# A change to a kernel

A Trainium2 kernel in raw Bass. Each change is traced through the code before it is run; then its result is given, and at the end why.

## The inputs

From the reference program:

~~~python
D_MODEL = 1024
BATCH = 1
SEQ = 256
DEPTH = 2
GDN_HEADS = D_MODEL // 256
GDN_DK = 128
GDN_DV = 128
GDN_CONV = 4
GDN_CHUNK = 64
MOBA_HEADS = D_MODEL // 128
MOBA_DH = 64
MOBA_BLOCK = 256
MOBA_TOPK = 3
MOBA_QCHUNK = 32
ROPE_DIMS = MOBA_DH // 4
ROPE_THETA = 500000.0
GDN_QK_W = GDN_HEADS * GDN_DK
GDN_V_W = GDN_HEADS * GDN_DV
MOBA_W = MOBA_HEADS * MOBA_DH
D_MIX = GDN_V_W + MOBA_W
IN_SPLITS = (GDN_QK_W, GDN_QK_W, GDN_V_W, GDN_HEADS, GDN_HEADS, GDN_V_W, MOBA_W, MOBA_W, MOBA_W)
N_IN = sum(IN_SPLITS)
D_FF = 256 * ((8 * D_MODEL // 3 + 255) // 256)
FFN_CONV = 3
DEEPNORM_ALPHA = (2 * DEPTH) ** 0.25
DEEPNORM_BETA = (8 * DEPTH) ** -0.25
LN_EPS = 1e-5
NORM_EPS = 1e-6
DEPTH_2 = 1
HEAD_DIM = 64
N_DIFF_HEADS = D_MODEL // 2 // (2 * HEAD_DIM)
DIFF_WIDTH = N_DIFF_HEADS * 2 * HEAD_DIM
N_DIL_HEADS = D_MODEL // 2 // HEAD_DIM
DIL_WIDTH = N_DIL_HEADS * HEAD_DIM
MIX_WIDTH = DIFF_WIDTH + DIL_WIDTH
DIL_PATTERNS = ((128, 1), (512, 4), (2048, 16))
def setup_inputs(seed=0):
    out = dict(first_inputs(seed))
    for name, value in second_inputs(seed + 1).items():
        if name != "x":
            out[name + "_2"] = value
    return out
def setup_inputs(seed=0):
    import zlib
    import numpy as np
    out = dict(_drawn_inputs(seed))
    spreads = {}
    factors = {'gdn_norm_g': 5.669,
     'ffn_conv_b': 5.227,
     'norm1_g_2': 2.776,
     'lam_q2_2': 5.885,
     'lam_k2_2': 4.862,
     'subln_g_2': 4.244,
     'norm2_g_2': 3.745,
     'norm_f_g_2': 2.871}
    for name, (base, spread) in spreads.items():
        noise = np.random.default_rng([zlib.crc32(name.encode()), seed]).standard_normal(out[name].shape)
        drawn = base * np.exp(spread * noise) if base else spread * noise
        out[name] = __import__('jax').numpy.asarray(drawn.astype(out[name].dtype))
    for name, factor in factors.items():
        out[name] = (out[name] * factor).astype(out[name].dtype)
    return out
~~~

## The kernel

This version passes the check below. Parts that the changes do not touch are left out, as marked.

~~~python
import numpy as np
from contextlib import ExitStack
import concourse.bass as bass
from concourse import mybir
F32 = mybir.dt.float32
U32 = mybir.dt.uint32
ACT = mybir.ActivationFunctionType
ALU = mybir.AluOpType
AX = mybir.AxisListType
P = 128
S = 256
T = S // P
D = 1024
KT = D // P
DEPTH = 2
H = 4
DK = 128
CHUNK = 64
FF = 2816
# ... lines 20 to 22 left out
NE, CAP = 16, 32
BUCKETS, BIAS_HEADS = 32, 12
# ... lines 25 to 29 left out
SBUF_FLOATS = 53200
# ... lines 31 to 43 left out
GU_RING = 4
HALF = FF // 2
HT = HALF // P
# ... lines 47 to 49 left out
UP_BANKS = (0, 1, 4, 5)
SECOND_BANKS = (0, 1, 4, 5, 4, 5, 4, 5, 4, 5, 4, 5)
# ... lines 52 to 58 stand in the diff
def constants():
    i = np.arange(P)[:, None]
    j = np.arange(P)[None, :]
    same = (i // CHUNK) == (j // CHUNK)
    neg = lambda ok: np.where(ok, 0.0, NEG)
    token, b = i % CHUNK, np.arange(CHUNK)[None, :]
    parts = {
# ... lines 66 to 83 left out
    for h in range(P // DH):
        for c in range(ROPE_HALF):
            a, b = h * DH + c, h * DH + ROPE_HALF + c
            cos[[a, b]] = np.cos(ang[:, c])
            sin[a], sin[b] = -np.sin(ang[:, c]), np.sin(ang[:, c])
    parts["cos"], parts["sin"] = cos, sin
    jj = np.arange(3 * P)[None, :]
# ... lines 91 to 98 stand in the diff
        cols += a.shape[1]
    return np.ascontiguousarray(np.concatenate([np.asarray(a, np.float32) for a in parts.values()], 1)), at
def bias_tables():
    rel = np.arange(-(S - 1), S + 1)
    n = np.abs(rel)
    half, exact = BUCKETS // 2, BUCKETS // 4
    nf = np.maximum(n, 1).astype(np.float32)
# ... lines 106 to 108 left out
    table = np.zeros((BUCKETS + 1, 2 * S), np.float32)
    table[bucket, np.arange(2 * S)] = 1.0
    table[BUCKETS] = np.where(count > 0, np.log(np.maximum(count, 1)), NEG)
# ... lines 112 to 127 left out
def build(nc, a, out, scratch, CAT):
    ctx = ExitStack()
    with ctx:
        free = SBUF_FLOATS
        arena = ctx.enter_context(nc.sbuf_tensor("arena", [P, free], F32))
        ps = [ctx.enter_context(nc.psum_tensor(f"bank{i}", [P, 512], F32)) for i in range(8)]
        sems = {}
        def sem(name):
            if name not in sems:
                sems[name] = ctx.enter_context(nc.semaphore(name))
            return sems[name]
        def at(l, name, k):
            return l * PER[name] + k
        class Region:
            def __init__(self, lo, hi):
                self.at, self.hi = lo, hi
            def take(self, *dims):
                n = int(np.prod(dims))
                assert self.at + n <= self.hi, (dims, self.at, n, self.hi)
                v = arena[:, self.at:self.at + n]
                self.at += n
                if len(dims) == 2:
                    v = v.rearrange("p (x y) -> p x y", y=dims[1])
                if len(dims) == 3:
                    v = v.rearrange("p (x y z) -> p x y z", y=dims[1], z=dims[2])
                if len(dims) == 4:
                    v = v.rearrange("p (x y z w) -> p x y z w", y=dims[1], z=dims[2], w=dims[3])
                return v
# ... lines 156 to 158 left out
        table = lambda name: const[:, CAT[name][0]:CAT[name][0] + CAT[name][1]]
        ident, ones = table("ident"), table("ones")
        ln_eps, norm_eps, subln_eps = (table("eps")[:, i:i + 1] for i in range(3))
        x = keep.take(T, D)
        xT = keep.take(KT, S)
        mixT = keep.take(KT, S)
# ... lines 165 to 172 left out
        gate_up_ring = Region(ring_at, free).take(GU_RING, 2, FF)
        down_region = Region(ring_at + GU_RING * 2 * FF, free)
        down_ring = [down_region.take(r, D) for _, r in DOWN_CHUNKS]
        after_experts_ring = down_region.at
        def slot(u, n=None):
# ... lines 178 to 213 left out
        att_probs_t = Region(kept_end, free).take(2, 4, S)
        out_square = q_squares.rearrange("p x y -> p (x y)").rearrange("p (x y) -> p x y", y=P)
        feed_forward = Region(kept_end, free)
        hidT = feed_forward.take(FT, S)
        ff_conv = feed_forward.take(3, 2, S)
        a_end = layer_scratch.at
# ... lines 220 to 245 stand in the diff
            v = c_tiny[:, second_tiny_at[0]:second_tiny_at[0] + n]
            second_tiny_at[0] += n
# ... lines 248 to 267 stand in the diff
            sp.dma_start(x[:, 0, :], a["x"][0, 0:P, :]).then_inc(sem("x_in0"), 16)
            sp.sem_inc(sem("rows_used"), ROW_UNITS)
# ... lines 270 to 281 left out
            def stream(l, u, halves, before=None):
                name, value = before or (used(l, u - RING) if u >= RING else used(l - 1, UNITS + u - RING))
                sp.wait_ge(sem(name), value)
                for to_, from_ in halves:
                    sp.dma_start(to_, from_).then_inc(sem(f"slot_in{u % RING}"), 16)
# ... lines 287 to 297 left out
            with sp.Fori(0, DEPTH) as l:
                name, value = used(l - 1, UNITS - RING)
                sp.wait_ge(sem(name), value)
# ... lines 301 to 303 left out
                for u, name in enumerate(UNITS_IN):
# ... lines 305 to 307 left out
                    if u == RING - 1:
                        sp.wait_ge(sem("x_rows"), at(l, "x_rows", 2))
                        c = a["gdn_conv_w"][bass.ds(l, 1)].rearrange("o j (t p) -> (o j t) p", p=P)
                        sp.dma_start(conv_rows[0:48, 0, :], c).then_inc(sem("conv_in"), 16)
                        f = a["ffn_conv_w"][bass.ds(l, 1)].rearrange("o j (t p) -> (o j t) p", p=P)
                        sp.dma_start(conv_rows[0:88, 1, :], f[0:88, :]).then_inc(sem("conv_in"), 16)
                        sp.dma_start(conv_rows[0:44, 2, :], f[88:132, :]).then_inc(sem("conv_in"), 8 * 2)
                        sp.dma_start(conv_rows[44:88, 2, :], a["ffn_conv_b"][bass.ds(l, 1)].rearrange("o (t p) -> (o t) p", p=P)).then_inc(sem("conv_in"), 16)
                        for i in range(2):
                            for to_, name_ in ((dt_bias, "gdn_dt_bias"), (a_log, "gdn_a_log")):
                                sp.dma_start(to_[CHUNK * i:CHUNK * i + CHUNK, :], a[name_][bass.ds(l, 1), i, :].broadcast_to([CHUNK, PAIRS])).then_inc(sem("small_in"), 16)
                        sp.dma_start(norm_gain, a["gdn_norm_g"][bass.ds(l, 1), :].rearrange("o p -> p o")).then_inc(sem("small_in"), 16)
                        sp.dma_start(ln_g, bcast(a["ln1_g"], l, D)).then_inc(sem("ln1_in"), 16)
                        sp.dma_start(ln_b, bcast(a["ln1_b"], l, D)).then_inc(sem("ln1_in"), 16)
                for i in range(2):
                    stream(l, U_OUT + i, rows(a["w_out"], l, 4 * i, 4, U_OUT + i))
                for i in range(11):
# ... lines 325 to 329 left out
                    if i == RING - 1:
                        sp.wait_ge(sem("x_rows"), at(l, "x_rows", 4))
                        sp.dma_start(ln_g, bcast(a["ln2_g"], l, D)).then_inc(sem("ln2_in"), 16)
                        sp.dma_start(ln_b, bcast(a["ln2_b"], l, D)).then_inc(sem("ln2_in"), 16)
# ... lines 334 to 338 left out
                stream(DEPTH, u, columns(a["w_in_2"], 0, c, 512, u), ("projected_2", 2 * (u - RING + 1)) if u >= RING else None)
            for i in range(2):
# ... lines 341 to 350 stand in the diff
                lo = j // D_RING * HALF + c0
# ... lines 352 to 374 stand in the diff
            stream_down(1, range(DOWNS))
            with sp.Fori(2, NE) as e:
                stream_gate_up(e, range(KT))
                stream_down(e, range(DOWNS))
            for t in range(T):
                sp.wait_ge(sem("final_rows"), t + 1)
                sp.dma_start(out[0, t * P:(t + 1) * P, :], x[:, t, :]).then_inc(sem("stored"), 16)
            sp.wait_ge(sem("stored"), 16 * T)
        @block.gpsimd
        def _(pool):
# ... lines 385 to 392 left out
            pool.dma_start(scratch.rearrange("h (p n) -> h p n", p=P), distance_bias[0:BIAS_HEADS, :].unsqueeze(1).broadcast_to([BIAS_HEADS, P, 2 * S])).then_inc(sem("bias_out"), 16)
            with pool.Fori(0, DEPTH) as l:
# ... lines 395 to 399 left out
                nc.gpsimd.tensor_tensor(att_q, att_q, q_swapped, ALU.add).then_inc(sem("q_rotated"), 1)
                pool.wait_ge(sem("rows_used"), l * ROW_UNITS + (ROW_UNITS + 1))
                pool.sem_inc(sem("gain_free"), 1)
                pool.dma_start(gain, a["norm1_g_2"].broadcast_to([P, D])).then_inc(sem("gain_in1"), 16)
            pool.wait_ge(sem("bias_out"), 16)
            for h in range(BIAS_HEADS):
                v = scratch[h:h + 1, P - 1:P - 1 + P * (2 * S - 1)].rearrange("o (p n) -> (o p) n", p=P)[:, 0:3 * P]
                pool.dma_start(bias12[:, h, :], v).then_inc(sem("bias_back"), 16)
            pool.dma_start(subln_gain, a["subln_g_2"].broadcast_to([P, P])).then_inc(sem("second_small_in"), 16)
# ... lines 409 to 414 stand in the diff
            pool.dma_start(gain, a["norm_f_g_2"].broadcast_to([P, D])).then_inc(sem("gain_in3"), 16)
        LAYER_PAIRS = [("causal", n) for n in range(4)]
# ... lines 417 to 430 left out
        def out_read(l, pairs, pi):
            kind = pairs[pi][0]
            done = sum(1 for k_, _ in pairs[:pi + 1] if k_ == kind)
            return (sem("diff_read"), done) if kind == "diff" else (sem("attended_read"), at(l, "attended_read", done))
        @block.tensor
        def _(pe):
            mm, tr = nc.tensor.matmul, nc.tensor.transpose
            def unit_in(l, u):
                r = u % RING
                halves = 1 if r == 0 else 0
                own = 0 if l is DEPTH else halves
                pe.wait_ge(sem(f"slot_in{r}"), l * (UNITS // RING * 32 - 16 * halves) + 32 * (u // RING + 1) - 16 * own)
# ... lines 443 to 460 left out
            def tokens(u, t, bank, half=None):
                w = slot(u, 512)
                for k in range(KT) if half is None else range(KT // 2 * half, KT // 2 * (half + 1)):
                    last = mm(ps[bank][:, :], xT[:, k, t * P:(t + 1) * P], w[:, k, :], start=(k == 0), stop=(k == KT - 1))
                return last
            def rows_product(l, lhsT, u0, tiles, ready, between=None, k_first=0):
                split = len(tiles) - 2
                done, K = 0, sum(tiles)
# ... lines 469 to 672 left out
                        pe.wait_ge(sem("squares"), at(l, "squares", 1))
# ... lines 674 to 836 left out
            def second_fill(i):
# ... lines 838 to 843 left out
                if i >= 16:
                    diff_mix_half(2 * (i - 16))
# ... lines 846 to 905 stand in the diff
                        last = tr(ps[HID_BANKS[b]][:, (m % 2) * P:(m % 2 + 1) * P], hidden[:, m, :], ident)
                    last.then_inc(sem("expert_hidden_transposed"), 1)
                for j in range(DOWNS):
                    half, b = j // D_RING, j % D_RING
                    c0, n = DOWN_CHUNKS[b]
                    if half == 0:
                        pe.wait_ge(sem("expert_hidden_copied"), e * 3 + c0 // 512 + 1)
                    pe.wait_ge(sem(f"d_in{b}"), e * 32 + 16 * (half + 1))
                    for r in range(n):
                        for q in range(4):
# ... lines 916 to 927 stand in the diff
        def _(act):
            f = nc.scalar.activation
            def copy_x1T(l, n):
                act.wait_ge(sem("x1_transposed"), at(l, "x1_transposed", 2 * n + 2))
                f(xT[:, 4:8, P:2 * P], ps[7][:, :].rearrange("p (x y) -> p x y", y=P), ACT.Copy).then_inc(sem("x1_copied"), 1)
            def attention(l, pairs, at_step={}):
                n = 2 * len(pairs)
                for i in range(n + 5):
# ... lines 936 to 944 left out
                    if 2 <= i < n + 2:
# ... lines 946 to 953 left out
                        f(PT[:, b // 2 % 2, 0:w:kts, (b % 2) * P:(b % 2 + 1) * P],
                          ps[transposed_bank(kind, b)][:, 0:w * P].rearrange("p (x y) -> p x y", y=P)[:, ::kts, :], ACT.Copy).then_inc(sem("probs_copied"), 1)
# ... lines 956 to 962 left out
            with act.Fori(0, DEPTH) as l:
# ... lines 964 to 971 left out
                def silu(i):
                    act.wait_ge(sem("convolved"), at(l, "convolved", i + 1))
                    v = qkv[:, CONV_CHANNELS[i]:CONV_CHANNELS[i] + 2, :]
                    if i in (2, 3):
                        to_ = v
                    else:
                        by_block = (key_blocks if i < 2 else value_blocks).rearrange("p (c g) i b -> p g i c b", g=PAIRS)
                        to_, v = by_block[:, i % 2], v.rearrange("p i (c b) -> p i c b", b=CHUNK)
# ... lines 980 to 1020 left out
                f(q_squares, qkv[:, 0:4, :], ACT.Square).then_inc(sem("squares"), 1)
# ... lines 1022 to 1068 left out
                def layer_norm_root(n, t):
                    act.wait_ge(sem("norm_stats"), at(l, "norm_stats", 2 * n + t + 1))
                    f(inv_std[:, t, :], mean_var[:, t, 1:2], ACT.Sqrt, bias=ln_eps).then_inc(sem("norm_root"), 1)
# ... lines 1072 to 1075 left out
                for j in range(FT + 1):
                    if j < FT:
# ... lines 1078 to 1080 left out
                        for gv in range(2):
                            c = gv * FT + j
                            last = f(ff_conv[:, j % 3, gv, :], ps[UP_BANKS[j % 4]][:, gv * S:(gv + 1) * S], ACT.Identity,
                                     scale=conv_w[:, 136 + c:137 + c], bias=conv_w[:, 180 + c:181 + c])
# ... lines 1085 to 1093 left out
                f(inv_rms[:, 0:1], sum_sq[:, 0:1], ACT.Sqrt, scale=1.0 / D, bias=norm_eps).then_inc(sem("first_rms_root"), 1)
                layer_norm_root(1, 1)
            L = DEPTH
            def rms(n, t):
                if n == 0:
                    act.wait_ge(sem("x_rows"), at(L, "x_rows", t + 1))
                elif n == 1:
# ... lines 1101 to 1108 stand in the diff
            copy_x1T(L, 0)
            def copy_projected(n):
# ... lines 1111 to 1114 left out
                f(d_, ps[SECOND_BANKS[n]][:, :], ACT.Copy).then_inc(sem("projected_2_read"), 1)
            act.wait_ge(sem("lambda_dots"), 1)
            f(lambda_parts[:, 2:4], lambda_parts[:, 0:2], ACT.Exp).then_inc(sem("lambda_exps"), 1)
            for n in range(4):
                copy_projected(n)
            def diff_roots():
                act.wait_ge(sem("diff_sums"), 1)
                f(lambda_parts, lambda_parts, ACT.Sqrt, scale=1.0 / P, bias=subln_eps).then_inc(sem("diff_root"), 1)
            def diff_mixed(t):
                act.wait_ge(sem("diff_transposed"), t + 1)
# ... lines 1125 to 1145 stand in the diff
                    f(expert_gate[0:64, c0:c0 + n], ps[b][0:64, 0:n], ACT.Silu).then_inc(sem("expert_silu"), 1)
                for b, (c0, n) in enumerate(PIECES):
# ... lines 1148 to 1153 stand in the diff
                last.then_inc(sem("expert_out"), 1)
            for t in range(T):
                rms(2, t)
        @block.vector
        def _(v):
            w = nc.vector
            def attention(l, pairs, at_step={}):
                n = 2 * len(pairs)
                for i in range(n + 5):
                    if i in at_step:
                        at_step[i]()
                    if i < n:
# ... lines 1166 to 1171 left out
                        for m in range(2):
                            if kind == "causal":
                                bias = table("causal")
                            else:
                                bias = bias12[:, pr if kind == "diff" else H + 2 * pr + m, :]
                            w.scalar_tensor_tensor(E[:, i % 4, m, 0:n_], ps[score_banks(kind, i)[m]][:, 0:n_], DH ** -0.5, bias[:, P - P * t:P - P * t + n_], ALU.mult, ALU.add)
                        v.drain()
                        w.tensor_reduce(neg_max[:, i % 4, :], E[:, i % 4, :, 0:n_], AX.X, ALU.max, negate=True).then_inc(sem("scores_biased"), 1)
# ... lines 1180 to 1251 left out
            with v.Fori(0, DEPTH) as l:
# ... lines 1253 to 1409 left out
                def partial(m):
                    v.wait_ge(sem("mix_partial"), at(l, "mix_partial", m + 1))
                    xs = x[:, m // 2, (m % 2) * 512:(m % 2 + 1) * 512]
                    w.scalar_tensor_tensor(xs, xs, ALPHA, ps[m % 2][:, :], ALU.mult, ALU.add).then_inc(sem("partial_added"), 1)
# ... lines 1414 to 1434 left out
            def rms(n, t, dst, done):
# ... lines 1436 to 1438 left out
                w.reciprocal(inv_rms[:, t:t + 1], inv_rms[:, t:t + 1])
                v.drain()
                w.scalar_tensor_tensor(dst[:, t, :], x[:, t, :], inv_rms[:, t:t + 1], gain, ALU.mult, ALU.mult).then_inc(sem(done), 1)
            L = DEPTH
# ... lines 1443 to 1449 stand in the diff
            v.drain()
            for n in range(2):
                last = w.tensor_reduce(lambda_parts[:, n:n + 1], lambda_vectors[:, 2 * n, :], AX.X, ALU.add)
# ... lines 1453 to 1458 left out
            v.wait_ge(sem("bias_back"), 16 * BIAS_HEADS)
            diff_sq = lambda_parts
            def diff_sums():
                squares = qaT.rearrange("p x y -> p (x y)")
# ... lines 1463 to 1466 left out
                w.tensor_reduce(diff_sq, squares.rearrange("p (a n) -> p a n", n=P), AX.X, ALU.add).then_inc(sem("diff_sums"), 1)
            def diff_scaled():
# ... lines 1469 to 1471 left out
                for t in range(T):
                    for h in range(H):
                        o_ = diff_out[:, t, h * P:(h + 1) * P]
                        last = w.scalar_tensor_tensor(o_, o_, diff_sq[:, 4 * t + h:4 * t + h + 1], subln_gain, ALU.mult, ALU.mult)
# ... lines 1476 to 1478 left out
                xs = x[:, m // 2, (m % 2) * 512:(m % 2 + 1) * 512]
                w.tensor_add(xs, xs, ps[4 + m % 2][:, :]).then_inc(sem("partial_added"), 1)
# ... lines 1481 to 1487 stand in the diff
                    v.wait_ge(sem("rows_used"), (DEPTH + 1) * ROW_UNITS + 2)
                for nh in range(2):
# ... lines 1490 to 1540 stand in the diff
                        m = 2 if odd == 0 or b < 2 else 1
                        if b < 2:
                            blocks = lambda y: y.rearrange("p (s n r) -> p r s n", n=P, r=2)[:, odd, :, :]
                        else:
# ... lines 1545 to 1550 stand in the diff
                last.then_inc(sem("expert_out"), 1)
                for t in range(T):
                    v.wait_ge(sem("expert_placed"), e * T + t + 1)
                    for nh in range(2):
# ... lines 1555 to 1563 stand in the diff
_INS = ["x", "w_in", "gdn_conv_w", "gdn_a_log", "gdn_dt_bias", "gdn_norm_g", "w_out", "ln1_g", "ln1_b", "w_up",
        "ffn_conv_w", "ffn_conv_b", "w_down", "ln2_g", "ln2_b", "norm1_g_2", "w_in_2", "lam_q1_2", "lam_k1_2",
        "lam_q2_2", "lam_k2_2", "subln_g_2", "w_out_2", "rel_bias_2", "norm2_g_2", "w_router_2", "w_gate_2",
        "w_up_2", "w_down_2", "norm_f_g_2"]
def kernel(**inputs):
    import concourse.bacc as bacc
    from concourse.bass_utils import run_bass_kernel_spmd
    nc = bacc.Bacc("TRN2", target_bir_lowering=False, num_devices=1)
# ... lines 1572 to 1577 stand in the diff
            v = np.ascontiguousarray(v.reshape(DEPTH, PAIRS, 2).transpose(0, 2, 1))
        arrays[name] = v.reshape(1, -1) if v.ndim == 1 else v
    a = {name: nc.dram_tensor("in_" + name, v.shape, mybir.dt.from_np(v.dtype), kind="ExternalInput").ap() for name, v in arrays.items()}
    out = nc.dram_tensor("out", (1, S, D), F32, kind="ExternalOutput").ap()
    scratch = nc.dram_tensor("bias_rows", (BIAS_HEADS, P * 2 * S), F32, kind="Internal").ap()
# ... lines 1583 to 1585 left out
~~~

## The check

Each version is built for the chip and then run in the instruction-level simulator with its race detector on. The run must end, and the outputs must be finite and agree with the reference within bounds. A version can fail by a data race, a semaphore race, a deadlock, NaN or inf, wrong values, a read of memory that it has not written, or a refusal by the build. The simulator fills memory that was never written with NaN and refuses most reads of bytes that still belong to an earlier tile.

## Change 1, to the kernel above

~~~diff
--- before.py
+++ after.py
@@ -52,7 +52,7 @@
 SECOND_FILL = {**{i: range(3 * i, 3 * i + 3) for i in range(8)}, 8: (24,), 9: (25,), 10: (26, 27), 11: (28, 29), 12: (30, 31)}
 SECOND_READS = {1: 4, 2: 5, 3: 6, 5: 7, 6: 8, 7: 9, 10: 10, 12: 11}
 AHEAD = 3
-XE_BANKS, FIRST = (3, 4, 6, 7), 4 * CAP
+EXTRA = GU_RING
 ROWS_BANKS = (2, 3, 6, 7)
 H2_BANKS = (0, 1, 4, 5)
 HID_BANKS, OUT_BANKS = (3, 4, 6), (6, 7, 3, 4)
@@ -91,8 +91,7 @@
     parts["causal"] = neg(jj <= i + P)
     parts["tok_row"] = np.broadcast_to(np.arange(S)[None, :], (P, S))
     parts["tok_col"] = np.concatenate([i, i + P], 1)
-    own = (np.arange(NE)[:, None] == (np.arange(NE * CAP) // CAP)[None, :]) * 1.0
-    parts["own"] = np.concatenate([own, np.zeros((P - NE, NE * CAP))])
+    parts["slot"] = np.broadcast_to((np.arange(P) % CAP)[None, :], (P, P))
     at, cols = {}, 0
     for name, a in parts.items():
         at[name] = (cols, a.shape[1])
@@ -220,26 +219,27 @@
         second_scratch = Region(after_experts_ring, free)
         normed_rows = second_scratch.take(T, D)
         gain = second_scratch.take(D)
-        chosen_x_t = second_scratch.take(KT, NE * CAP)
-        one_hot = second_scratch.take(T, NE * CAP)
         c_tiny = second_scratch.take(320)
-        c_end = second_scratch.at
+        bias12_at = second_scratch.at
+        out_quarters = second_scratch.take(D)
+        gate_up_extra = second_scratch.take(2, FF)
         second_attention = Region(after_ring, after_experts_ring)
         qaT, kaT, qdT, kdT = (second_attention.take(4, S) for _ in range(4))
         va, vd = second_attention.take(T, 512), second_attention.take(T, 512)
         scores_2 = second_attention.take(4, 2, S)
         probs_t_2 = second_attention.take(2, 4, S)
-        bias12 = Region(after_experts_ring + T * D + D, free).take(BIAS_HEADS, 3 * P)
+        bias12 = Region(bias12_at, free).take(BIAS_HEADS, 3 * P)
         diff_out = second_attention.take(T, 512)
-        bias_scratch = Region(max(c_end, a_end), free)
+        bias_scratch = Region(a_end, free)
         distance_bias, bucket_table, bucket_bias = bias_scratch.take(2 * S), bias_scratch.take(2 * S), bias_scratch.take(BIAS_HEADS)
         mix_flat = mixT.rearrange("p x y -> p (x y)")
         expert_gate = mix_flat[:, 0:HALF]
         expert_x = xT.rearrange("p x y -> p (x y)")[:, 0:KT * CAP].rearrange("p (k s) -> p k s", s=CAP)
         placing = xT.rearrange("p x y -> p (x y)")[:, 256:512]
         hidden_t = xT.rearrange("p x y -> p (x y)")[:, 512:512 + (HT + 1) * 64].rearrange("p (k s) -> p k s", s=64)
-        out_quarters = normed_rows.rearrange("p x y -> p (x y)")[:, D:2 * D]
-        hidden = normed_rows.rearrange("p x y -> p (x y)")[:, 0:6 * P].rearrange("p (m n) -> p m n", n=P)
+        hidden = xT.rearrange("p x y -> p (x y)")[:, 1280:1280 + 6 * P].rearrange("p (m n) -> p m n", n=P)
+        gathered = mix_flat[:, HALF:HALF + 256]
+        one_hot = mix_flat[:, HALF + 256:HALF + 512].rearrange("p (t n) -> p t n", n=P)
         second_tiny_at = [0]
         def second_tiny(*dims):
             n = int(np.prod(dims))
@@ -248,20 +248,17 @@
             assert second_tiny_at[0] <= 320
             return v if len(dims) == 1 else v.rearrange("p (x y) -> p x y", y=dims[1])
         router_w = second_tiny(KT, NE)
-        topidx = second_tiny(CAP)[0:NE, :].bitcast(U32)
+        router_gain = second_tiny(KT)
         sum_sq, inv_rms = second_tiny(T), second_tiny(T)
         neg_lambda = second_tiny(1)
         subln_gain = Region(second_attention.at, after_experts_ring).take(P)
         lambda_vectors = Region(second_attention.at + P, after_experts_ring).take(4, DH)
         lambda_parts = Region(second_attention.at + P + 256, after_experts_ring).take(8)
-        router, rmax, rsum = second_tiny(T, NE), second_tiny(T), second_tiny(T)
-        affT = one_hot.rearrange("p x y -> p (x y)")[0:NE, 0:S]
-        affW = one_hot.rearrange("p x y -> p (x y)")[0:NE, S:2 * S]
-        topv = chosen_x_t.rearrange("p x y -> p (x y)")[0:NE, 0:CAP]
-        topf = chosen_x_t.rearrange("p x y -> p (x y)")[0:NE, 64:64 + CAP]
-        spread = chosen_x_t.rearrange("p x y -> p (x y)")[0:NE, 512:1024]
-        rep = chosen_x_t.rearrange("p x y -> p (x y)")[0:NE, 1024:1280]
-        places, affinity = second_tiny(NE), second_tiny(NE)
+        router, rmax, rsum = second_tiny(T, NE + 1), second_tiny(T), second_tiny(T)
+        slots, chosen_pair, places = second_tiny(T, NE + 1), second_tiny(T, 2), second_tiny(2)
+        topv = second_tiny(8)[0:NE, :]
+        routing = xT.rearrange("p x y -> p (x y)")[0:NE, 1280:2048].rearrange("p (x y) -> p x y", y=S)
+        affT, affW, taken = (routing[:, i, :] for i in range(3))
         block = ctx.enter_context(nc.Block())
         @block.sync
         def _(sp):
@@ -341,10 +338,11 @@
                 stream(DEPTH, 6 + i, rows(a["w_out_2"], 0, 4 * (1 - i), 4, 6 + i), ("projected_2", 2 * (3 + i)))
             sp.sem_inc(sem("gate_up_free"), GU_RING)
             sp.sem_inc(sem("down_free"), D_RING)
-            def gate_up(e, k):
+            def gate_up(e, k, slot_):
+                to_ = gate_up_extra if slot_ == EXTRA else gate_up_ring[:, slot_]
                 for n, w in enumerate(("w_gate_2", "w_up_2")):
-                    sp.dma_start(gate_up_ring[:, k % GU_RING, n, :], a[w][0, bass.ds(e, 1), k * P:(k + 1) * P, :].rearrange("o p n -> (o p) n")
-                                 ).then_inc(sem(f"gu_in{k % GU_RING}"), 16)
+                    sp.dma_start(to_[:, n, :], a[w][0, bass.ds(e, 1), k * P:(k + 1) * P, :].rearrange("o p n -> (o p) n")
+                                 ).then_inc(sem(f"gu_in{slot_}"), 16)
             def down(e, j):
                 b = j % D_RING
                 c0, r = DOWN_CHUNKS[b]
@@ -352,23 +350,26 @@
                 sp.dma_start(down_ring[b].rearrange("p r n -> p (r n)"), a["w_down_2"][0, bass.ds(e, 1), lo:lo + r * P, :].rearrange("o (p r) n -> (o p) (r n)", p=P)
                              ).then_inc(sem(f"d_in{b}"), 16)
             sp.wait_ge(sem("projected_2"), 12)
-            gate_up(0, 0)
+            gate_up(0, 0, 0)
             sp.wait_ge(sem("attended"), at(DEPTH, "attended", 8))
-            gate_up(0, 3)
+            gate_up(0, 3, 3)
+            gate_up(0, 4, EXTRA)
             for k in range(D_RING):
                 down(0, k)
             sp.wait_ge(sem("rows_used"), (DEPTH + 1) * ROW_UNITS + 2)
-            gate_up(0, 1)
-            gate_up(0, 2)
+            gate_up(0, 1, 1)
+            gate_up(0, 2, 2)
             def stream_gate_up(e, ks):
                 for k in ks:
                     sp.wait_ge(sem("gate_up_free"), e * KT + k + 1)
-                    gate_up(e, k)
+                    gate_up(e, k, (k + GU_RING - 1) % GU_RING)
             def stream_down(e, ks):
                 for k in ks:
                     sp.wait_ge(sem("down_free"), e * DOWNS + k + 1)
                     down(e, k)
-            stream_gate_up(0, range(GU_RING, KT))
+            for k in range(GU_RING + 1, KT):
+                sp.wait_ge(sem("gate_up_free"), k)
+                gate_up(0, k, (k - 1) % GU_RING)
             stream_gate_up(1, range(0, 2))
             stream_down(0, range(D_RING, DOWNS))
             stream_gate_up(1, range(2, KT))
@@ -409,6 +410,7 @@
             for n, name in enumerate(("lam_q1_2", "lam_k1_2", "lam_q2_2", "lam_k2_2")):
                 pool.dma_start(lambda_vectors[:, n, :], a[name].broadcast_to([P, DH])).then_inc(sem("second_small_in"), 16)
             pool.dma_start(router_w, a["w_router_2"][0].rearrange("(k p) e -> p k e", p=P)).then_inc(sem("second_small_in"), 16)
+            pool.dma_start(router_gain, a["norm2_columns"]).then_inc(sem("second_small_in"), 16)
             pool.wait_ge(sem("h1_rows"), DEPTH + 1)
             pool.dma_start(gain, a["norm2_g_2"].broadcast_to([P, D])).then_inc(sem("gain_in2"), 16)
             pool.wait_ge(sem("h2_rows"), T)
@@ -846,60 +848,74 @@
                     diff_mix_half(2 * (i - 16) + 1)
             pe.wait_ge(sem("projected_2_read"), 3)
             attention(L, SECOND_PAIRS, {i: lambda i=i: second_fill(i) for i in range(20)})
+            def rows_transposed(t):
+                pe.wait_ge(sem("second_rows"), t + 1)
+                for kh in range(2):
+                    for k in range(4):
+                        last = tr(ps[H2_BANKS[2 * t + kh]][:, k * P:(k + 1) * P], x[:, t, (4 * kh + k) * P:(4 * kh + k + 1) * P], ident)
+                    last.then_inc(sem("h2_transposed"), 1)
+            def logits(t):
+                pe.wait_ge(sem("h2_copied"), 2 * t + 2)
+                for k in range(KT):
+                    last = mm(ps[2 + t][:, 0:NE], xT[:, k, t * P:(t + 1) * P], router_w[:, k, :], start=(k == 0), stop=(k == KT - 1))
+                last.then_inc(sem("logits"), 1)
             unit_in(L, 6)
             for t in range(T):
                 for k in range(4):
                     if t == 0:
                         pe.wait_ge(sem("attended_read"), at(L, "attended_read", k + 1))
+                    elif k == 1:
+                        rows_transposed(0)
+                    elif k == 3:
+                        logits(0)
                     for nh in range(2):
                         last = mm(ps[ROWS_BANKS[2 * t + nh]][:, :], mixT[:, 4 + k, t * P:(t + 1) * P], slot(6, 1024)[:, k, nh * 512:(nh + 1) * 512], start=(k == 0), stop=(k == 3))
                 last.then_inc(sem("rows_used" if t else "rows_t0"), 2 if t else 1)
+            rows_transposed(1)
+            logits(1)
             for t in range(T):
-                pe.wait_ge(sem("h2_rows"), t + 1)
-                for kh in range(2):
-                    for k in range(4):
-                        last = tr(ps[H2_BANKS[2 * t + kh]][:, k * P:(k + 1) * P], normed_rows[:, t, (4 * kh + k) * P:(4 * kh + k + 1) * P], ident)
-                    last.then_inc(sem("h2_transposed"), 1)
-                pe.wait_ge(sem("h2_copied"), 2 * t + 2)
-                for k in range(KT):
-                    last = mm(ps[2 + t][:, 0:NE], xT[:, k, t * P:(t + 1) * P], router_w[:, k, :], start=(k == 0), stop=(k == KT - 1))
-                last.then_inc(sem("logits"), 1)
-            pe.wait_ge(sem("affinities"), 1)
+                pe.wait_ge(sem("affinities"), t + 1)
+                tr(ps[6][0:NE, t * P:(t + 1) * P], router[:, t, 0:NE], ident).then_inc(sem("affinities_transposed"), 1)
+            pe.wait_ge(sem("chosen"), 1)
             for t in range(T):
-                last = tr(ps[3][0:NE, t * P:(t + 1) * P], router[:, t, :], ident)
-            last.then_inc(sem("affinities_transposed"), 1)
-            pe.wait_ge(sem("chosen"), 1)
-            mm(ps[6][:, :], ones[0:NE, :], spread, start=True, stop=True)
-            mm(ps[7][:, 0:NE], rep[:, 0:P], ident[0:NE, 0:NE], start=True, stop=True)
-            mm(ps[7][:, NE:2 * NE], rep[:, P:2 * P], ident[0:NE, 0:NE], start=True, stop=True).then_inc(sem("choice_spread"), 1)
-            pe.wait_ge(sem("one_hot"), 1)
-            for k in range(KT):
+                last = tr(ps[7][:, NE * t:NE * t + NE], affW[:, t * P:(t + 1) * P], ident[0:NE, 0:NE])
+            last.then_inc(sem("slots_transposed"), 1)
+            def rows_gathered(done):
+                pe.wait_ge(sem("one_hot"), done)
                 for t in range(T):
-                    last = mm(ps[4 + k // 4][:, (k % 4) * P:(k % 4 + 1) * P], normed_rows[:, t, k * P:(k + 1) * P], one_hot[:, t, 0:FIRST], start=(t == 0), stop=(t == T - 1))
-                if k % 4 == 3:
-                    last.then_inc(sem("chosen_tokens"), 1)
-            def other_experts_tokens():
-                pe.wait_ge(sem("chosen_tokens_copied"), 2)
-                for k in range(KT):
-                    if k >= 4:
-                        pe.wait_ge(sem("chosen_tokens_copied"), 2 + k - 3)
-                    for t in range(T):
-                        last = mm(ps[XE_BANKS[k % 4]][:, 0:NE * CAP - FIRST], normed_rows[:, t, k * P:(k + 1) * P], one_hot[:, t, FIRST:NE * CAP], start=(t == 0), stop=(t == T - 1))
-                    last.then_inc(sem("chosen_tokens"), 1)
-            def expert(e, between=None):
+                    for q in range(4):
+                        last = mm(ps[7][32 * q:32 * q + 32, 0:256], one_hot[:, t, 32 * q:32 * q + 32], normed_rows[:, t, 256 * q:256 * q + 256], start=(t == 0), stop=(t == T - 1))
+                last.then_inc(sem("rows_gathered"), 1)
+                for t in range(T):
+                    last = mm(ps[2][:, 400:402], one_hot[:, t, :], chosen_pair[:, t, :], start=(t == 0), stop=(t == T - 1))
+                last.then_inc(sem("places_found"), 1)
+            def gathered_transposed(done):
+                pe.wait_ge(sem("gathered_copied"), done)
+                for h in range(2):
+                    last = tr(ps[7][:, 256 + h * P:256 + (h + 1) * P], gathered[:, h * P:(h + 1) * P], ident)
+                last.then_inc(sem("gathered_transposed"), 1)
+            pe.wait_ge(sem("h2_rows"), T)
+            rows_gathered(1)
+            gathered_transposed(1)
+            def expert(e, first=False):
                 pe.wait_ge(sem("expert_tokens"), e + 1)
                 for k in range(KT):
-                    if k == GU_RING and between:
-                        between()
-                    s_ = k % GU_RING
-                    pe.wait_ge(sem(f"gu_in{s_}"), e * (KT // GU_RING * 32) + 32 * (k // GU_RING + 1))
+                    if first and k == EXTRA:
+                        s_, weights = EXTRA, gate_up_extra
+                        pe.wait_ge(sem(f"gu_in{EXTRA}"), 32)
+                    elif first:
+                        n = k if k < EXTRA else k - 1
+                        s_, weights = n % GU_RING, gate_up_ring[:, n % GU_RING]
+                        pe.wait_ge(sem(f"gu_in{s_}"), 32 * (n // GU_RING + 1))
+                    else:
+                        n = k + GU_RING - 1
+                        s_, weights = n % GU_RING, gate_up_ring[:, n % GU_RING]
+                        pe.wait_ge(sem(f"gu_in{s_}"), e * (KT // GU_RING * 32) + 32 * (n // GU_RING))
                     for b, (c0, n) in enumerate(PIECES):
                         for q in range(4):
                             c = (q % 2) * HALF + c0
-                            last = mm(ps[b][32 * q:32 * q + 32, 0:n], expert_x[:, k, :], gate_up_ring[:, s_, q // 2, c:c + n], start=(k == 0), stop=(k == KT - 1))
+                            last = mm(ps[b][32 * q:32 * q + 32, 0:n], expert_x[:, k, :], weights[:, q // 2, c:c + n], start=(k == 0), stop=(k == KT - 1))
                     last.then_inc(sem("gate_up_free"), 1)
-                if between:
-                    pe.wait_ge(sem("chosen_tokens_copied"), 2 + KT)
                 for b, (c0, n) in enumerate(PIECES):
                     pe.wait_ge(sem("expert_hidden"), e * 3 + b + 1)
                     for m in (2 * b, 2 * b + 1):
@@ -916,12 +932,17 @@
                             last = mm(ps[5][32 * q:32 * q + 32, 0:256], hidden_t[:, c0 // P + r, 32 * half:32 * half + 32], down_ring[b][:, r, 256 * q:256 * q + 256],
                                       start=(j == 0 and r == 0), stop=(j == DOWNS - 1 and r == n - 1))
                     last.then_inc(sem("down_free"), 1)
+                    if j == 1:
+                        rows_gathered(e + 2)
+                    if j == 4:
+                        gathered_transposed(e + 2)
+                pe.wait_ge(sem("placing_ready"), e + 1)
                 pe.wait_ge(sem("expert_out"), 2 * e + 2)
                 for t in range(T):
                     for nh in range(2):
                         last = mm(ps[OUT_BANKS[2 * t + nh]][:, :], placing[:, t * P:(t + 1) * P], out_quarters[:, nh * 512:(nh + 1) * 512], start=True, stop=True)
                     last.then_inc(sem("expert_placed"), 1)
-            expert(0, other_experts_tokens)
+            expert(0, True)
             with pe.Fori(1, NE) as e:
                 expert(e)
         @block.scalar
@@ -1101,8 +1122,10 @@
                     act.wait_ge(sem("second_rows"), t + 1)
                 else:
                     act.wait_ge(sem("expert_added"), NE * T - T + t + 1)
-                squares = (xT if (n, t) == (1, 0) else mixT).rearrange("p x y -> p (x y)")[:, 0:D]
-                f(squares, x[:, t, :], ACT.Square, accum_out=sum_sq[:, t:t + 1])
+                f(normed_rows[:, t, :], x[:, t, :], ACT.Square, accum_out=sum_sq[:, t:t + 1])
+                if n == 1:
+                    act.wait_ge(sem("h2_transposed"), 2 * t + 1)
+                    f(xT[:, 0:4, t * P:(t + 1) * P], ps[H2_BANKS[2 * t]][:, :].rearrange("p (x y) -> p x y", y=P), ACT.Copy).then_inc(sem("h2_copied"), 1)
                 act.drain()
                 f(inv_rms[:, t:t + 1], sum_sq[:, t:t + 1], ACT.Sqrt, scale=1.0 / D, bias=norm_eps).then_inc(sem("rms_root"), 1 if n else 2)
             rms(0, 1)
@@ -1125,21 +1148,15 @@
                 f(mixT[:, 0:4, t * P:(t + 1) * P], ps[4 + t][:, :].rearrange("p (x y) -> p x y", y=P), ACT.Copy).then_inc(sem("diff_mixed"), 1)
             attention(L, SECOND_PAIRS, {i: lambda n=n: copy_projected(n) for i, n in SECOND_READS.items()}
                       | {13: diff_roots, 15: lambda: diff_mixed(0), 16: lambda: diff_mixed(1)})
+            def copy_gathered(done):
+                act.wait_ge(sem("rows_gathered"), done)
+                f(gathered, ps[7][:, 0:256], ACT.Copy).then_inc(sem("gathered_copied"), 1)
             for t in range(T):
                 rms(1, t)
-                for kh in range(2):
-                    act.wait_ge(sem("h2_transposed"), 2 * t + kh + 1)
-                    f(xT[:, 4 * kh:4 * kh + 4, t * P:(t + 1) * P], ps[H2_BANKS[2 * t + kh]][:, :].rearrange("p (x y) -> p x y", y=P), ACT.Copy).then_inc(sem("h2_copied"), 1)
-            act.wait_ge(sem("router_rows"), 1)
             for t in range(T):
-                last = f(router[:, t, :], router[:, t, :], ACT.Exp, bias=rmax[:, t:t + 1], accum_out=rsum[:, t:t + 1])
-            last.then_inc(sem("router_exps"), 1)
-            for i in range(2):
-                act.wait_ge(sem("chosen_tokens"), i + 1)
-                f(chosen_x_t[:, 4 * i:4 * i + 4, 0:FIRST], ps[4 + i][:, :].rearrange("p (x y) -> p x y", y=P), ACT.Copy).then_inc(sem("chosen_tokens_copied"), 1)
-            for k in range(KT):
-                act.wait_ge(sem("chosen_tokens"), 2 + k + 1)
-                f(chosen_x_t[:, k, FIRST:NE * CAP], ps[XE_BANKS[k % 4]][:, 0:NE * CAP - FIRST], ACT.Copy).then_inc(sem("chosen_tokens_copied"), 1)
+                act.wait_ge(sem("router_bias"), t + 1)
+                f(router[:, t, 0:NE], ps[2 + t][:, 0:NE], ACT.Exp, scale=inv_rms[:, t:t + 1], bias=rmax[:, t:t + 1], accum_out=rsum[:, t:t + 1]).then_inc(sem("router_exps"), 1)
+            copy_gathered(1)
             with act.Fori(0, NE) as e:
                 for b, (c0, n) in enumerate(PIECES):
                     act.wait_ge(sem("gate_up_free"), GU_RING + e * KT + KT)
@@ -1148,6 +1165,7 @@
                     act.wait_ge(sem("expert_hidden_transposed"), e * 3 + b + 1)
                     last = f(hidden_t[:, 4 * b:4 * b + 4, :], ps[HID_BANKS[b]][:, 0:S].rearrange("p (x y) -> p x y", y=64), ACT.Copy)
                     last.then_inc(sem("expert_hidden_copied"), 1)
+                copy_gathered(e + 2)
                 act.wait_ge(sem("down_free"), e * DOWNS + DOWNS + D_RING)
                 for q in range(2):
                     last = f(out_quarters[32 * q:32 * q + 32, 256 * q:256 * q + 256], ps[5][32 * q:32 * q + 32, 0:256], ACT.Copy)
@@ -1443,7 +1461,11 @@
             copy_x0T(at(L, "x0_transposed", 2))
             rms(0, 1, normed_rows, "h1_rows")
             copy_x1T(L, 0)
-            v.wait_ge(sem("second_small_in"), 96)
+            v.wait_ge(sem("second_small_in"), 112)
+            w.tensor_mul(router_w, router_w, router_gain.unsqueeze(2).broadcast_to([P, KT, NE]))
+            w.memset(slots[:, :, NE:NE + 1], -1.0)
+            w.memset(router[:, :, NE:NE + 1], 0.0)
+            w.tensor_copy(chosen_pair[:, :, 0], table("tok_col"))
             for n in range(2):
                 w.tensor_mul(lambda_vectors[:, 2 * n, :], lambda_vectors[:, 2 * n, :], lambda_vectors[:, 2 * n + 1, :])
             w.tensor_scalar(subln_gain, subln_gain, 1.0 - LAMBDA_INIT, None, ALU.mult)
@@ -1481,7 +1503,7 @@
             attention(L, SECOND_PAIRS, {13: diff_sums, 15: diff_scaled, 17: lambda: diff_partial(0), 18: lambda: diff_partial(1),
                                         19: lambda: diff_partial(2), 20: lambda: diff_partial(3)})
             v.drain()
-            for t in range(T):
+            def second_rows(t):
                 if t == 0:
                     v.wait_ge(sem("rows_t0"), at(L, "rows_t0", 1))
                 else:
@@ -1490,51 +1512,66 @@
                     xs = x[:, t, nh * 512:(nh + 1) * 512]
                     last = w.tensor_add(xs, xs, ps[ROWS_BANKS[2 * t + nh]][:, :])
                 last.then_inc(sem("second_rows"), 1)
-                v.drain()
+                v.wait_ge(sem("h2_transposed"), 2 * t + 2)
+                w.tensor_copy(xT[:, 4:8, t * P:(t + 1) * P], ps[H2_BANKS[2 * t + 1]][:, :].rearrange("p (x y) -> p x y", y=P)).then_inc(sem("h2_copied"), 1)
                 rms(1, t, normed_rows, "h2_rows")
+            def router_bias(t):
+                v.wait_ge(sem("logits"), t + 1)
+                w.tensor_reduce(rmax[:, t:t + 1], ps[2 + t][:, 0:NE], AX.X, ALU.max, negate=True)
+                v.drain()
+                w.tensor_mul(rmax[:, t:t + 1], rmax[:, t:t + 1], inv_rms[:, t:t + 1]).then_inc(sem("router_bias"), 1)
+            def affinities(t):
+                v.wait_ge(sem("router_exps"), t + 1)
+                w.reciprocal(rsum[:, t:t + 1], rsum[:, t:t + 1])
+                v.drain()
+                w.tensor_scalar(router[:, t, 0:NE], router[:, t, 0:NE], rsum[:, t:t + 1], None, ALU.mult).then_inc(sem("affinities"), 1)
+            second_rows(0)
+            router_bias(0)
+            second_rows(1)
+            router_bias(1)
+            affinities(0)
+            affinities(1)
             for t in range(T):
-                v.wait_ge(sem("logits"), t + 1)
-                lg = ps[2 + t][:, 0:NE]
-                w.tensor_copy(router[:, t, :], lg)
-                w.tensor_reduce(rmax[:, t:t + 1], lg, AX.X, ALU.max, negate=True)
-            v.drain().then_inc(sem("router_rows"), 1)
-            v.wait_ge(sem("router_exps"), 1)
-            w.reciprocal(rsum, rsum)
-            v.drain()
-            w.tensor_mul(router, router, rsum.unsqueeze(2).broadcast_to([P, T, NE])).then_inc(sem("affinities"), 1)
-            v.wait_ge(sem("affinities_transposed"), 1)
-            w.tensor_copy(affT, ps[3][0:NE, 0:S])
+                v.wait_ge(sem("affinities_transposed"), t + 1)
+                w.tensor_copy(affT[:, t * P:(t + 1) * P], ps[6][0:NE, t * P:(t + 1) * P])
             v.drain()
             for r in range(CAP // 8):
                 cur = affT if r % 2 == 0 else affW
                 nxt = affW if r % 2 == 0 else affT
-                w.max(topv[:, 8 * r:8 * r + 8], cur)
-                v.drain()
-                w.max_index(topidx[:, 8 * r:8 * r + 8], topv[:, 8 * r:8 * r + 8], cur)
-                w.match_replace(nxt, topv[:, 8 * r:8 * r + 8], cur, -1.0)
-                v.drain()
-            w.tensor_copy(topf, topidx)
+                w.max(topv, cur)
+                v.drain()
+                w.match_replace(nxt, topv, cur, -1.0)
+                v.drain()
+            w.tensor_scalar(taken, affT, 0.0, None, ALU.is_lt)
             v.drain()
-            w.tensor_mul(spread.rearrange("p (e s) -> p e s", s=CAP), topf.unsqueeze(1).broadcast_to([NE, NE, CAP]), table("own")[0:NE, :].rearrange("p (e s) -> p e s", s=CAP))
-            w.tensor_copy(rep[:, 0:P].rearrange("p (q s) -> p q s", s=CAP), topf.unsqueeze(1).broadcast_to([NE, 4, CAP]))
-            w.tensor_copy(rep[:, P:2 * P].rearrange("p (q s) -> p q s", s=CAP), topv.unsqueeze(1).broadcast_to([NE, 4, CAP]))
+            w.tensor_tensor_scan(affW, taken, taken, 0.0, ALU.add, ALU.max)
+            v.drain()
+            w.tensor_mul(affW, affW, taken)
             v.drain().then_inc(sem("chosen"), 1)
-            v.wait_ge(sem("choice_spread"), 1)
-            for t in range(T):
-                last = w.tensor_scalar(one_hot[:, t, :], ps[6][:, :], table("tok_col")[:, t:t + 1], None, ALU.is_equal)
-            last.then_inc(sem("one_hot"), 1)
-            w.tensor_copy(places, ps[7][:, 0:NE])
-            w.tensor_copy(affinity, ps[7][:, NE:2 * NE])
+            v.wait_ge(sem("slots_transposed"), 1)
+            w.tensor_scalar(slots[:, :, 0:NE], ps[7][:, 0:T * NE].rearrange("p (t n) -> p t n", n=NE), -1.0, None, ALU.add)
             v.drain()
-            def expert(e, first=False):
-                v.wait_ge(sem("chosen_tokens_copied"), 2 if first else 2 + KT)
-                w.tensor_copy(expert_x, chosen_x_t[:, :, bass.ds(e * CAP, CAP)])
-                w.tensor_scalar(placing, table("tok_row"), places[:, bass.ds(e, 1)], affinity[:, bass.ds(e, 1)], ALU.is_equal, ALU.mult)
-                v.drain().then_inc(sem("expert_tokens"), 1)
-                if first:
-                    v.wait_ge(sem("chosen_tokens"), 2 + KT)
-                    w.memset(hidden[64:P, 5, :], 0.0)
-                    w.memset(out_quarters, 0.0)
+            def one_hot_rows(e):
+                w.tensor_copy(chosen_pair[:, :, 1:2], router[:, :, bass.ds(e, 1)])
+                for t in range(T):
+                    last = w.tensor_scalar(one_hot[:, t, :], table("slot"), slots[:, t, bass.ds(e, 1)], None, ALU.is_equal)
+                last.then_inc(sem("one_hot"), 1)
+            def tokens(done):
+                v.wait_ge(sem("places_found"), done)
+                w.tensor_copy(places, ps[2][:, 400:402])
+                v.wait_ge(sem("gathered_transposed"), done)
+                w.tensor_copy(expert_x.rearrange("p (q h) s -> p h q s", h=2), ps[7][:, 256:512].rearrange("p (h q s) -> p h q s", q=4, s=CAP)).then_inc(sem("expert_tokens"), 1)
+            def placing_ready():
+                v.drain()
+                w.tensor_scalar(placing, table("tok_row"), places[:, 0:1], places[:, 1:2], ALU.is_equal, ALU.mult).then_inc(sem("placing_ready"), 1)
+            one_hot_rows(0)
+            tokens(1)
+            placing_ready()
+            w.memset(hidden[64:P, 5, :], 0.0)
+            w.memset(out_quarters, 0.0)
+            v.drain()
+            def expert(e):
+                one_hot_rows(e + 1)
                 for b, (c0, n) in enumerate(PIECES):
                     v.wait_ge(sem("expert_silu"), e * 3 + b + 1)
                     for odd in range(2):
@@ -1545,6 +1582,7 @@
                             blocks = lambda y: y.rearrange("p (n r) -> p r n", r=3)[:, odd::2, :]
                         last = w.tensor_mul(hidden[64 * odd:64 * odd + 64, 2 * b:2 * b + m, :], blocks(expert_gate[0:64, c0:c0 + n]), blocks(ps[b][64:P, 0:n]))
                     last.then_inc(sem("expert_hidden"), 1)
+                tokens(e + 2)
                 v.wait_ge(sem("down_free"), e * DOWNS + DOWNS + D_RING)
                 for q in (2, 3):
                     last = w.tensor_copy(out_quarters[32 * q:32 * q + 32, 256 * q:256 * q + 256], ps[5][32 * q:32 * q + 32, 0:256])
@@ -1555,9 +1593,8 @@
                         xs = x[:, t, nh * 512:(nh + 1) * 512]
                         last = w.tensor_add(xs, xs, ps[OUT_BANKS[2 * t + nh]][:, :])
                     last.then_inc(sem("expert_added"), 1)
-                v.drain()
-            expert(0, True)
-            with v.Fori(1, NE) as e:
+                placing_ready()
+            with v.Fori(0, NE) as e:
                 expert(e)
             for t in range(T):
                 rms(2, t, x, "final_rows")
@@ -1572,6 +1609,7 @@
     consts, cat = constants()
     table, takes = bias_tables()
     arrays = {"consts": consts, "bias_table": table, "takes": takes}
+    arrays["norm2_columns"] = np.ascontiguousarray(np.asarray(inputs["norm2_g_2"]).reshape(KT, P).T)
     for name in _INS:
         v = np.ascontiguousarray(inputs[name])
         if name in ("gdn_dt_bias", "gdn_a_log"):
~~~

### Trace

1. The hunks, in order.
- Constants: `XE_BANKS, FIRST` become `EXTRA = 4`; table `own` becomes `slot`.
- Layout: `chosen_x_t` goes. `out_quarters` and `gate_up_extra` are taken after `c_tiny`; `bias12` starts there too; `bias_scratch` starts at `a_end`; `hidden` moves into `xT`; `gathered` and `one_hot` go into `mixT`.
- Tiny tiles: `router_gain`, `slots`, `chosen_pair`, `places`; `affT`, `affW`, `taken` in `xT[1280:2048]`.
- SP: slot numbering, `gu_in4`, waits on `gate_up_free`.
- Pool: one more DMA on `second_small_in`.
- PE: transposes raw `x` (banks 0, 1, 4, 5), logits (banks 2, 3), affinities (bank 6), gathers (banks 7, 2).
- ACT: squares go into `normed_rows`; scaled Exp from PSUM; `copy_gathered`.
- DVE: scan-based slots, `tokens`, `placing_ready`.
- Host: `norm2_columns`.

2. Space. `ring_at` and `DOWN_CHUNKS` are left out, so no total can be formed. After `after_experts_ring` the old region held 2048+1024+4096+1024+320 = 8512 floats. The new one holds 2048+1024+320+1024+5632 = 10048. `c_tiny` use is 128+8+2+2+1+34+2+2+34+4+2+8 = 227, under 320.

3. Does `gate_up_extra` overwrite `bias12` while it is read? Relative to `bias12_at`, `bias12` covers 0..4608 and the extra slot covers 1024..6656. SP issues `gate_up(0, 4, EXTRA)` after `sp.wait_ge(sem("attended"), at(DEPTH, "attended", 8))`. The bias is read by DVE's score step, which precedes the probabilities that PE's output matmuls consume. The increments of `attended` and `SECOND_PAIRS` are left out; if the count names the last dilated pair, the data chain orders it.

4. When does `bias12` get written? Pool loads it after its layer loop and `bias_out`; it now sits 320 floats higher, clear of `c_tiny`. Its overlap with the first layers' scratch depends on offsets left out.

5. Gate/up ring. `gate_up_free` starts at 4; after PE finishes global step g it is 5+g. Expert 0 uses slots 0,1,2,3,E,0,1,2. For k=5 SP waits for 5 (step 0 done, slot 0); k=6 waits 6 (slot 1); k=7 waits 7 (slot 2). Expert 1, k=0: slot 3, wait 9, meaning step 4 is done; slot 3 was last read at step 3. For k=1: slot 0, wait 10, step 5 done, which read slot 0. For k=4: slot 3, wait 13, step 8 done, which read slot 3. Expert 15, k=7: slot 2, wait 128, step 123 = (15, 3), slot 2. Each load follows its last reader.

6. `gu_in` counts. After expert 0: slots 0..2 hold 64, slot 3 holds 32. Expert 1, k=0: n=3, wait 64+0 = 64 on slot 3, the second load. k=1: n=4, wait 96, third load of slot 0. k=4: n=7, wait 96 on slot 3. k=5: n=8, wait 128. Expert 2, k=0: wait 128 on slot 3, the fourth load. The counts match. `second_small_in` has subln, four lambdas, router and gain: 7×16 = 112.

7. Squares now land in `normed_rows[:, t]`. For `rms(0, 1)`, DVE's write of tile 1 follows the root, which follows `act.drain()`. For n=1 likewise, assuming the left-out wait in DVE's `rms` is on `rms_root`. For n=2 the last reader is `rows_gathered(17)` in expert 15, before `expert_placed` and `expert_added`. Ordered.

8. `h2_copied` now has two writers. ACT increments after `h2_transposed` ≥ 2t+1, DVE after ≥ 2t+2. `logits(0)` waits for 2. Tile 1's increments need `rows_transposed(1)`, which PE issues after `logits(0)`, and the t=1 rows matmuls. So 2 can only be met by both tile-0 copies, and 4 needs all four. No ambiguity remains. Deadlock: DVE's `second_rows(0)` needs `rows_t0`, incremented before PE reaches t=1, k=1. The chain advances.

9. PSUM during the second rows. Tile 0 uses banks 2, 3; tile 1 accumulates in 6, 7. `logits(0)` writes bank 2 after `second_rows` 1, so DVE's adds are complete. `logits(1)` writes bank 3, after `second_rows` 2. `rows_transposed(1)` writes banks 4, 5, last read by `diff_partial`, earlier on DVE. DVE reduces bank 2, then ACT reads it after `router_bias`. Both are serial.

10. Bank 6, the affinity transposes. PE runs `pe.wait_ge(sem("affinities"), t + 1)` then `tr(ps[6][0:NE, t * P:(t + 1) * P], ...)` with `then_inc(sem("affinities_transposed"), 1)` per tile. DVE runs `affinities(0)`, `affinities(1)`, then `v.wait_ge(sem("affinities_transposed"), t + 1)` and `w.tensor_copy(affT[...], ps[6][0:NE, t * P:(t + 1) * P])`. Is the t=0 copy ordered against the t=1 transpose? The copy waits only for count 1. The second transpose waits for `affinities` 2, which DVE increments just before it reaches that copy. Neither waits on the other. The copy reads bank 6, partitions 0..15, columns 0..127; the transpose writes bank 6, partitions 0..15, columns 128..255. The Trainium skill, "PSUM — Partial Sum Buffer", states that two engines on the same bank and quadrant collide even at disjoint columns. The old code incremented once after both transposes. This pair is unordered, and both become ready on the same event.

11. Bank 7 in the gather. `rows_gathered(1)` follows `one_hot`, issued after DVE's read of bank 7 for `slots` and a drain. The four groups sit in separate quadrants. ACT copies columns 0..255; PE's transposes wait on `gathered_copied`. DVE reads columns 256..511 after `gathered_transposed`. The placing matmul into bank 7 waits on `expert_out` 2e+2, whose DVE half comes after `tokens(e + 2)`. The next gather follows gate/up and `expert_hidden`, after DVE's adds. Closed.

12. Bank 2, columns 400..401. Written at j=1, after `expert_hidden` 3, so DVE has read the pieces. DVE's `places` copy precedes the `expert_tokens` increment that releases the next gate/up into bank 2.

13. `xT` aliases. ACT's copies into `xT` follow the projections. `routing` is written after `logits(1)`. `hidden` shares those bytes; its memset follows `tokens(1)`, after PE read `affW`. `one_hot_rows(e + 1)` follows `tokens(e + 1)`, which waited on `places_found`. `placing_ready` follows `expert_placed`.

14. Values. The scan gives max(state+taken, taken), a running count; times `taken`, minus 1, gives slots 0..31 or −1. Four replace rounds end in `affT`. Column 16 of `slots` is −1, so the extra gather yields zeros. Folding the gain into `router_w` and scaling by `inv_rms` reproduces the logits.

15. Weighing. Ring counts, semaphores and arithmetic hold on the printed lines. Steps 2 to 4 leave open a space refusal and an overlap, neither shown. Step 10 shows a bank-and-quadrant conflict in bank 6 on every schedule, since no semaphore relates the two instructions. The forecast is a data race there.

Verdict before the run: it fails with a data race (chance of passing: 30 in 100).

### Result

The version failed with a data race.

~~~text
PsumBankConflict: PSUM bank conflict (core 0): PE WRITE(bank6) and the earlier DVE READ(bank6) both use PSUM bank 6, partitions 0-31, and nothing orders them: the earlier instruction is DVE instruction #829 and engine PE is only synchronized with DVE instructions through #828.
Prior Instruction I-5344 : DVE TensorCopy wait:S[affinities_transposed]>=1 out=[dt.float32@arena_set+5646:[[53200, 16], [1, 128]]] in=[dt.float32@bank6_set:[[512, 16], [1, 128]]] 
Current Instruction I-3026 :  PE Matmult wait:S[affinities]>=2 out=[dt.float32@bank6_set+128:[[512, 16], [1, 128]]] in=[dt.float32@arena_set:[[53200, 128], [1, 128]], dt.float32@arena_set+45539:[[53200, 128], [1, 16]]] start_tensor_calc=True stop_tensor_calc=True is_transpose=True tile_size=(128, 32) tile_position=(0, 0)  update:S[affinities_transposed]++1
~~~

## Trying a fix

Step 10 found it: DVE #829 (I-5344), reading `bank6` after `affinities_transposed` >= 1, against PE's I-3026, writing `bank6`+128 after `affinities` >= 2. PE knows DVE only through #828. The copies must wait for both transposes; no bank or earlier increment needs moving.

~~~diff
--- before.py
+++ after.py
@@ -1533,5 +1533,5 @@
             affinities(1)
             for t in range(T):
-                v.wait_ge(sem("affinities_transposed"), t + 1)
+                v.wait_ge(sem("affinities_transposed"), T)
                 w.tensor_copy(affT[:, t * P:(t + 1) * P], ps[6][0:NE, t * P:(t + 1) * P])
             v.drain()
~~~

Each transpose increments once, so count T = 2 puts both PE writes before either DVE read. DVE issues `affinities(0)` and `affinities(1)` before waiting, so no deadlock arises; space and counts are unchanged. The other printed uses of banks 2, 6 and 7 look ordered. The remaining risk is a later fault in the gather or extra-slot code that this conflict hid, including the overlap with `bias12`, which rests on left-out lines. Chance of passing: 82 in 100.

The patched version passed the check.

The run confirms that the simulator accepts the patched version; that version was not run on a chip. The wait for `T` cures the fault: both transposes now precede either copy. It gives up the overlap of tile 0's copy with tile 1's transpose, and keeps the change's increment per tile. The forecast's reservation about `bias12` rests on left-out lines, as it says. The printed lines show no second place to mend.

## Why change 1 failed

The deciding rule comes from the Trainium skill, "PSUM — Partial Sum Buffer": two engines may not use one bank and quadrant at once, even at disjoint columns. Before the change, a single increment after both transposes into `ps[3]` held back the copy. By that page a chip raises `PSUM_COLLISION` and can return wrong data when the two overlap (not run).

The trace in hindsight. Step 10 decided it, though its "both become ready on the same event" is inexact: tile 0's copy also needs tile 0's transpose to be done. Steps 2, 3, 4 and 7 rested on left-out lines. The patched version keeps those lines and passes, which settles space and the `bias12` overlap in the simulator.

To carry over. When one increment after a loop of PSUM writes becomes one increment per trip, check whether the reader of trip t and the writer of a later trip, on another engine, share a bank and quadrant. Disjoint columns do not separate them; a different bank, a different quadrant or a wait does.
